# A change to a kernel

A Trainium2 kernel in raw Bass. Each change is traced through the code before it is run; then its result is given, and at the end why.

## The inputs

From the reference program:

~~~python
D_MODEL = 1024
BATCH = 1
SEQ = 1024
DEPTH = 2
DEC_BATCH = 1
DEC_SEQ = 32
PAST_LEN = 512
CHUNK = 64
N_EVEN = (DEPTH + 1) // 2
N_ODD = DEPTH // 2
SSM_WIDTH = D_MODEL // 2
SSM_GROUP = 16
SSM_GROUPS = SSM_WIDTH // SSM_GROUP
SSM_STATE = 64
DT_MIN = 1e-3
DT_MAX = 1e-1
HEAD_DIM = 64
N_HEADS = (D_MODEL // 2) // HEAD_DIM
N_KV_HEADS = 2
GQ = N_HEADS // N_KV_HEADS
WINDOW = 128
WINDOW_CHUNKS = WINDOW // CHUNK
ROPE_THETA = 10000.0
EVEN_IN = SSM_WIDTH + (N_HEADS + 2 * N_KV_HEADS) * HEAD_DIM
CONV_WIDTH = 3
N_MEM = 256
X_HEADS = 4
X_HEAD_DIM = D_MODEL // X_HEADS
D_FF = 2816
EPS = 1e-6
NEG = -1e30
kernel_name = 'hybrid_s5_swa_shortconv_stream_step'
F32 = jnp.float32
~~~

The reference program's inputs, by name, type and shape:

~~~text
x_prompt: float32 [1, 1024, 1024]
x_sample: float32 [1, 32, 1024]
mem_prompt: float32 [1, 256, 1024]
cache_win_k: float32 [1, 1, 128, 2, 64]
cache_win_v: float32 [1, 1, 128, 2, 64]
state_ssm_re: float32 [1, 1, 32, 64]
state_ssm_im: float32 [1, 1, 32, 64]
state_conv_mix: float32 [1, 1, 2, 1024]
state_conv_ffn: float32 [2, 1, 2, 2816]
cache_mem_k: float32 [2, 1, 256, 4, 256]
cache_mem_v: float32 [2, 1, 256, 4, 256]
norm_mix: float32 [2, 1024]
norm_xattn: float32 [2, 1024]
norm_ffn: float32 [2, 1024]
norm_final: float32 [1024]
w_in_even: float32 [1, 1024, 1280]
w_out_even: float32 [1, 1024, 1024]
ssm_a_re: float32 [1, 32, 64]
ssm_a_im: float32 [1, 32, 64]
ssm_log_dt: float32 [1, 32, 64]
ssm_b_re: float32 [1, 32, 64, 16]
ssm_b_im: float32 [1, 32, 64, 16]
ssm_c_re: float32 [1, 32, 16, 64]
ssm_c_im: float32 [1, 32, 16, 64]
ssm_d: float32 [1, 32, 16]
w_glu: float32 [1, 512, 512]
attn_sinks: float32 [1, 8]
w_in_odd: float32 [1, 1024, 3072]
conv_mix_w: float32 [1, 3, 1024]
w_out_odd: float32 [1, 1024, 1024]
xattn_wq: float32 [2, 1024, 1024]
xattn_wkv: float32 [2, 1024, 2048]
xattn_wo: float32 [2, 1024, 1024]
ffn_w_up: float32 [2, 1024, 5632]
ffn_conv_w: float32 [2, 3, 2816]
ffn_w_down: float32 [2, 2816, 1024]
~~~

## The kernel

This version passes the check below. Parts that the changes do not touch are left out, as marked.

~~~python
from contextlib import ExitStack
import numpy as np
import concourse.bass as bass
from concourse import mybir
F32, F32R, I32 = mybir.dt.float32, mybir.dt.float32r, mybir.dt.int32
ALU = mybir.AluOpType
ACT = mybir.ActivationFunctionType
AX = mybir.AxisListType
P = 128
D, KT = 1024, 8
SEQ, DEC = 1024, 32
NCH, CW = 3, 354
TW = NCH * CW
S0 = TW - DEC
# ... lines 15 to 17 left out
CK, NCK = 8, SEQ // 8
CC = NCK + 1 + DEC // CK
NEG = -1e30
BLK = 1024
VALUE_BANKS = ((4, 5), (0, 3))
PHASES = [("kv", 32, 32), ("inp", 10, 16), ("outb", 4, 16), ("glu", 2, 4), ("outa", 4, 16), ("x0", 16, 40), ("f0", 66, 132),
          ("c1", 32, 56), ("x1", 16, 40), ("f1", 66, 132)]
N0, T0 = {}, {}
_n = _t = 0
for _name, _b, _tl in PHASES:
    N0[_name], T0[_name] = _n, _t
    _n, _t = _n + _b, _t + _tl
NBLOCKS, NTILES = _n, _t
# ... lines 31 to 33 left out
for _name, _w in [("g_mix0", 8), ("g_x0", 8), ("g_f0", 8), ("g_mix1", 8), ("g_x1", 8), ("g_f1", 8), ("g_fin", 8),
                  ("cm_w", 24), ("cm_s", 16), ("cf_w0", 66), ("cf_s0", 44), ("cf_w1", 66), ("cf_s1", 44),
                  ("sink", 8), ("a_re", 16), ("a_im", 16), ("log_dt", 16), ("h0_re", 16), ("h0_im", 16)]:
# ... lines 37 to 43 stand in the diff
        self.sem, self.n = sem, len(names)
        self.k = {x: i + 1 for i, x in enumerate(names)}
    def at(self, name, i=0):
        return self.sem, i * self.n + self.k[name]
GAIN = {"inp": "g_mix0", "x0": "g_x0", "f0": "g_f0", "c1": "g_mix1", "x1": "g_x1", "f1": "g_f1", "fin": "g_fin"}
QSLOT = {"k": 0, "q0": 1, "q1": 0, "q2": 1, "q3": 0}
# ... lines 50 to 56 left out
def build(nc, a):
    with ExitStack() as ctx:
        cursor = [16512]
        def place(name, shape, dt=F32, offset=None):
            size = (4 * int(np.prod(shape[1:])) + 31) // 32 * 32
            if offset is None:
                offset = cursor[0]
                cursor[0] += size
            return nc.alloc_sbuf_tensor_at(name, shape, dt, offset=(offset + 31) // 32 * 32)
# ... lines 66 to 68 left out
            def put(name, shape, dt=F32):
                t = place(name, shape, dt, offset=pos[0])
                pos[0] += (4 * int(np.prod(shape[1:])) + 31) // 32 * 32
                assert pos[0] <= limit, (name, pos[0] - limit)
                return t
            return put
        def sem(name):
            return ctx.enter_context(nc.semaphore(name))
        X = place("X", [P, KT, TW])
        xh_off = cursor[0]
# ... lines 79 to 81 left out
        WR = place("WR", [P, 2, BLK])
# ... lines 83 to 87 left out
        HL = place("HL", [P, 2, TW], F32R)
        hh_end = cursor[0]
        rstd_off = cursor[0]
        RSTD = place("RSTD", [P, TW])
        LNV = place("LNV", [P, TW])
        COL = place("COL", [P, NCOL])
        IDENT = place("IDENT", [P, P])
        ONES = place("ONES", [P, P])
        EPSC = place("EPSC", [P, 1])
        RHO8 = place("RHO8", [P, 16])
        SMALL = place("SMALL", [P, 64])
        arena, end = cursor[0], 229344
        put = region(arena, end)
        MR = put("MR", [P, KT, NMEM])
        MH = put("MH", [P, KT, NMEM], F32R)
        ML = put("ML", [P, KT, NMEM], F32R)
# ... lines 104 to 109 stand in the diff
        T1, T2 = put("T1", [P, 16, 8, 16]), put("T2", [P, 16, 8, 16])
        T3 = place("T3", [P, 16, 8, 16], offset=xh_off + 4 * 4 * 2048)
        BTP = put("BTP", [P, 2, 16, P])
        KR = put("KR", [P, 512])
# ... lines 114 to 116 left out
        CRD, NCID = put("CRD", [P, 16, 32]), put("NCID", [P, 16, 32])
# ... lines 118 to 121 left out
        put = region(hh_off, hh_end)
        ERP, EIP = put("ERP", [P, 16, NCK + 1]), put("EIP", [P, 16, NCK + 1])
        put = region(arena, end)
        UJ = put("UJ", [P, 4, CK, CC])
        Q = put("Q", [P, 4, TW])
        KB = put("KB", [P, 1408])
# ... lines 128 to 130 left out
        ROT = put("ROT", [P, P])
        vtt_off = arena + 4 * (4 * CK * CC + 4 * TW + 2 * 1408 + 2 * 64 + 3 * 256 + P)
        VTT = put("VTT", [P, TW])
        KS = place("KS", [P, 512], offset=vtt_off)
        QS = put("QS", [P, 4, P])
        OS = put("OS", [P, 512])
        put = region(hh_off, hh_end)
        COS, SIN = put("COS", [P, TW]), put("SIN", [P, TW])
        QR = put("QR", [P, 2, TW])
        UG = place("UG", [P, 32, CC], offset=arena)
        SB = place("SB", [P, 2, 8, 256], offset=wh_off)
        PT = place("PT", [P, 8, 2, P], offset=rstd_off)
        put = region(xh_off, x_end)
        BT = put("BT", [P, 2, 16, P])
# ... lines 145 to 151 stand in the diff
        GY = place("GY", [P, 4, TW], offset=hh_off)
        put = region(arena + 4 * 4 * CK * CC, end)
        GH, GL = put("GH", [P, 4, TW], F32R), put("GL", [P, 4, TW], F32R)
        put = region(arena, end)
        SQ = put("SQ", [P, 2, TW])
        XQ = place("XQ", [P, 2, TW], offset=arena)
        XQH, XQL = put("XQH", [P, 2, TW], F32R), put("XQL", [P, 2, TW], F32R)
        KX = put("KX", [P, 2, 2, NMEM])
        KXH, KXL = put("KXH", [P, 2, 2, NMEM], F32R), put("KXL", [P, 2, 2, NMEM], F32R)
        VX = put("VX", [P, 2, 2, 2, P])
        VXH, VXL = put("VXH", [P, 2, 2, 2, P], F32R), put("VXL", [P, 2, 2, 2, P], F32R)
        PX = put("PX", [P, 3, NMEM])
        NX = put("NX", [P, 3, 4])
        put = region(arena + (2 * 4 * TW + 31) // 32 * 32, end)
# ... lines 166 to 174 left out
        def col(name, j=0, w=1):
            c = COLS[name][0] + j
            return COL[:, c:c + w]
        def kv_slot(s):
            return (WR[:, s, :], WH[:, s, :], WL[:, s, :]) if s < 2 else (WX[:, s - 2, :], WHX[:, s - 2, :], WLX[s - 2][:])
# ... lines 180 to 186 left out
        w_raw = [sem("w_raw_even"), sem("w_raw_odd")]
        kv_raw = [sem(f"kv_raw{x}") for x in range(4)]
        w_hi, w_lo = sem("w_hi"), sem("w_lo")
        tile_done = sem("tile_done")
# ... lines 191 to 193 left out
        par_ld, par_vec, par_pe, par_dma, par_act = (sem("par_" + x) for x in ("loads", "vec", "pe", "dma", "act"))
        x_ld, ready = sem("x_load"), sem("constants_ready")
# ... lines 196 to 202 stand in the diff
            n_rs[q] = sem(f"norm_{q}_rstd")
        add = {q: sem(f"add_{q}") for q in ADDS}
        names = []
        for x in INP:
# ... lines 207 to 212 left out
            elif x != "VT":
                names += [x]
        ivec = Steps(sem("inp_vec"), names)
# ... lines 216 to 224 stand in the diff
        ssm_ld, cm_ld = sem("ssm_loads"), sem("ssm_cm_load")
        ssm_v, ssm_copy = sem("ssm_v"), sem("ssm_v_copied")
        ssm_rot, ssm_scan = sem("ssm_rotation"), sem("ssm_scan")
        ssm_y, ssm_act = sem("ssm_y"), sem("ssm_y_copied")
        y_out, y_in, small_out = sem("y_to_dram"), sem("y_back"), sem("new_state_out")
# ... lines 230 to 232 left out
        glu_vec = Steps(sem("glu_vec"), ["z"] + [f"bl{j}" for j in four] + [f"gl{j}" for j in four]
                        + [s + str(j) for j in four for s in ("mul", "lo")])
# ... lines 235 to 242 left out
            xp[l] = Steps(sem(f"x{l}_pe"), skew(lambda k: [("S", 0), ("T", 2)] + [("Vs", 4)] * (k == 4) + [("Va", 8)] * (k == 8), 11, ["Vb0"]))
# ... lines 244 to 258 left out
        fin = sem("fin_y")
        mark = {"H": 26, "S": 30}
        block = ctx.enter_context(nc.Block())
        @block.vector
        def _(dv):
            def chain(s):
                count = [0]
                def do(ins):
                    count[0] += 1
                    ins.then_inc(s, 1)
                    dv.wait_ge(s, count[0])
                    return count[0]
                do.count = count
                return do
# ... lines 273 to 382 left out
            mark["P"] = do(dv.tensor_tensor(PI[:], PI[:], T1[:], ALU.add))
# ... lines 384 to 388 left out
            do(dv.tensor_tensor(T2[:], T2[:], T3[:], ALU.add))
            mark["C"] = do(dv.tensor_scalar(T2[:], T2[:], -1.0, None, ALU.mult))
# ... lines 391 to 396 stand in the diff
                                        op0=ALU.mult, op1=ALU.subtract).then_inc(n_lo[q], 1)
            def last_adds(ph, first_tile, nxt):
                for m in range(KT + 1):
                    if m < KT:
                        dv.wait_ge(tile_done, first_tile + m)
                        dv.wait_ge(add[ph], ADDS[ph] - 2 * KT + m + 1)
# ... lines 403 to 409 stand in the diff
            dv.wait_ge(kv_copy, 32)
            dv.wait_ge(tile_done, N0["inp"])
# ... lines 412 to 418 left out
            for j, x in enumerate(INP):
                ps = pset(j % 2)
                if x != "VT":
                    dv.wait_ge(tile_done, T0["inp"] + j + 1)
# ... lines 423 to 425 left out
                if x in ("k", "q0", "q1", "q2", "q3"):
                    if x == "q1":
                        dv.wait_ge(*ivec.at("rotS_k"))
                    if x in ("q2", "q3"):
                        dv.wait_ge(*ivec.at({"q2": "rot_q0", "q3": "rot_q1"}[x]))
                    dv.tensor_tensor(tiled(QR[:, QSLOT[x], :]), ps, tiled(RSTD[:]), ALU.mult).then_inc(ivec.sem, 1)
                elif x == "v":
# ... lines 433 to 438 stand in the diff
                    dv.tensor_copy(UJ[:, t, :, 0:NCK], LNV[:, 0:SEQ].rearrange("p (c j) -> p j c", j=CK)).then_inc(ivec.sem, 1)
                    dv.tensor_copy(UJ[:, t, :, NCK + 1:CC], LNV[:, S0:TW].rearrange("p (c j) -> p j c", j=CK)).then_inc(ivec.sem, 1)
                elif x[0] == "R":
# ... lines 442 to 447 left out
                    dv.wait_ge(*ivec.at("cos_" + y))
                    if y == "k":
                        dv.tensor_tensor(KB[:, P:P + SEQ], LNV[:, 0:SEQ], qr[:, 0:SEQ], ALU.add).then_inc(ivec.sem, 1)
# ... lines 451 to 466 stand in the diff
                if values:
                    nj = P if scores else DEC
                    dv.wait_ge(*aa_act.at("esink", j))
# ... lines 470 to 484 left out
                if values:
                    dv.wait_ge(*ab_pe.at("PV", j))
                    dv.wait_ge(*ab_vec.at("rec", j))
                    for g in range(2):
                        dv.tensor_tensor(OS[0:nj, :].rearrange("p (j g d) -> p j g d", j=4, g=2)[:, :, g, :],
                                         PS[0:nj, 6:8, :].rearrange("p b (j g d) -> p (b j) g d", j=2, g=2)[:, :, g, 64 * g:64 * g + 64],
                                         SMX[0:nj, z, 48:56].rearrange("p (j g) -> p j g", g=2)[:, :, g].unsqueeze(2).to_broadcast([nj, 4, 64]),
# ... lines 492 to 513 stand in the diff
            dv.wait_ge(ssm_rot, mark["S"])
            dv.memset(GY[:, :, SEQ:S0], 0.0).then_inc(glu_vec.sem, 1)
# ... lines 516 to 737 left out
        def _(pe):
# ... lines 739 to 753 left out
            def block_b(n, s, marks, H=HH, L=HL, k0=0):
                pe.wait_ge(w_lo, n + 1)
                for o in range(4):
# ... lines 757 to 759 left out
                    for k in range(2):
                        wh, wl = lhs(k)
                        for c in range(NCH):
                            mm = mms(PS[:, 3 * (o % 2) + c, 0:CW], wh, wl, chunk(H[:, k0 + k, :], c), chunk(L[:, k0 + k, :], c),
# ... lines 764 to 770 stand in the diff
                    pe.matmul(PS[:, 6 + c % 2, 0:CW], ONES[:], chunk(RSTD[:], c), start=True, stop=True).then_inc(n_tot[q], 1)
# ... lines 772 to 823 left out
            for j, x in enumerate(INP):
# ... lines 825 to 834 left out
                elif x[0] == "R":
# ... lines 836 to 838 left out
                    for c in range(NCH):
                        mm = pe.matmul(PS[:, 3 * s + c, 0:CW], ROT[:], chunk(QR[:, QSLOT[x[1:]], :], c), start=True, stop=True)
                    mm.then_inc(tile_done, 1)
                else:
                    tile_a(n, n % 2, s, split="inp" if j == 0 else None)
# ... lines 844 to 859 stand in the diff
                if not (isinstance(k, int) and k == 1):
                    pe.wait_ge(*ab_act.at("YB", k - 2))
                    pe.nop(nofuse=True)
                for b in range(4):
                    if b >= 2:
                        pe.wait_ge(*ab_act.at(("PTa", "PTb")[b - 2], j))
                        pe.nop(nofuse=True)
                    for h in (2 * b, 2 * b + 1):
                        for kt in range(2):
                            mm = pe.transpose(PS[:, 4 + b % 2, ((h % 2) * 2 + kt) * P:((h % 2) * 2 + kt) * P + nj],
                                              SB[0:nj, z, h, kt * P:(kt + 1) * P], IDENT[0:nj, 0:nj])
                    mm.then_inc(ab_pe.sem, 1)
                pe.wait_ge(*ab_vec.at("PTd", j))
                for h in range(8):
                    for kt in range(2):
                        mm = pe.matmul(PS[0:nj, 6 + h // 4, h % 4 * P:h % 4 * P + P], PT[:, h, kt, 0:nj], vb(kt),
                                       start=(kt == 0), stop=(kt == 1), skip_group_check=True)
                mm.then_inc(ab_pe.sem, 1)
                pe.wait_ge(*ab_vec.at("OS", j))
                for c in range(4):
                    mm = pe.transpose(PS[:, 4, c * P:c * P + nj], OS[0:nj, c * P:(c + 1) * P], IDENT[0:nj, 0:nj])
                mm.then_inc(ab_pe.sem, 1)
            def values(k):
                if isinstance(k, int):
                    return lambda kt: VB[:, k + kt, :]
# ... lines 885 to 893 stand in the diff
                    if k >= 4:
                        pe.wait_ge(ssm_copy, k - 3)
                    for q in range(2):
                        mm = pe.matmul(PS[64 * q:64 * q + 64, 4 + k % 4, 0:CC], BT[:, ri, t, 64 * q:64 * q + 64], UG[:, 2 * t + q, :],
# ... lines 898 to 928 stand in the diff
            for o in range(4):
# ... lines 930 to 941 left out
            for b in range(4):
                block_b(n + b, b % 2, [(add["out"], 16 + 4 * b + o - 1) if 4 * b + o >= 2 else glu_act.at(f"sig{2 + o}") for o in range(4)],
                        H=XH, L=XL, k0=4 + 2 * (b // 2))
# ... lines 945 to 1008 left out
                def queries(nb):
                    for s in (0, 1):
                        pe.wait_ge(w_lo, nb + (s + 1))
                        pe.wait_ge(add["out" if l == 0 else "c1"], 31 + s)
                        tile_a(0, s, s, wait_lo=False, split=q if s == 0 else None)
                        if s == 0:
                            norm_total(q)
# ... lines 1016 to 1091 left out
        def _(sp):
# ... lines 1093 to 1095 left out
            def block_at(n):
                return a["w"][bass.ds(n, 1)].rearrange("o p n -> (o p) n")
            for s in range(4):
# ... lines 1099 to 1115 stand in the diff
            sp.wait_ge(outs, 16 * KT)
        @block.gpsimd
        def _(pool):
            def lo_block(n, s):
                pool.wait_ge(w_hi, n + 1)
# ... lines 1121 to 1127 stand in the diff
                    pool.wait_ge(n_sum[q], m)
                    pool.tensor_tensor(RSTD[:], RSTD[:], sq, ALU.add).then_inc(n_sum[q], 1)
            done = [0]
            def blocks(upto):
                lo, hi = done[0] // 2, upto // 2
                with pool.Fori(lo, hi) as i:
                    for s in (0, 1):
                        lo_block(i * 2 + s, s)
                done[0] = upto
            with pool.Fori(0, N0["inp"] // 4) as i:
                for s in range(4):
# ... lines 1139 to 1149 stand in the diff
                ins.then_inc(ssm_rot, 1)
                pool.wait_ge(ssm_rot, rot[0])
            rot = [0]
# ... lines 1153 to 1155 left out
            for lo, w, so in segments:
                hr, hi = HR[:, :, lo:lo + w], HI[:, :, lo:lo + w]
# ... lines 1158 to 1176 left out
            do(pool.tensor_copy(HR[:, :, NCK + 1], col("h0_re", 0, 16)))
            do(pool.tensor_copy(HI[:, :, NCK + 1], col("h0_im", 0, 16)))
# ... lines 1179 to 1209 left out
        def _(act):
            def hi_block(n, s):
                act.wait_ge(w_raw[s], (n - s) * 8 + (16 - 8 * N0["inp"]))
                act.activation(WH[:, s, :], WR[:, s, :], ACT.Copy).then_inc(w_hi, 1)
            def step(n, s, tiles):
                act.wait_ge(tile_done, tiles)
# ... lines 1216 to 1225 stand in the diff
                for c in range(NCH):
                    act.wait_ge(n_tot[q], c + 1)
# ... lines 1228 to 1237 left out
            def kv_block(part, q, s):
# ... lines 1239 to 1243 left out
                if part % 2 == 0:
                    act.activation(KVS[:, part % 2, bass.ds(q * 4 + (s - 8 * part), 1), :].rearrange("p o m -> p (o m)"),
                                   PS[:, 3 * (s % 2), 0:NMEM], ACT.Copy).then_inc(kv_copy, 1)
                elif s % 2:
                    for mt in range(2):
# ... lines 1249 to 1271 stand in the diff
                act.dma_start(t[:], a[nm]).then_inc(par_ld, 16)
            for part in range(4):
# ... lines 1274 to 1282 left out
                else:
                    for s in range(4):
                        kv_block(3, 6, s)
                    parameters()
                    act.wait_ge(ready, 2)
# ... lines 1288 to 1294 stand in the diff
                act.wait_ge(kv_copy, 8 * part + 8)
                act.dma_start(a["memkv"][part], KVS[:, part % 2].rearrange("p b m -> p (b m)")).then_inc(kv_out[part], 16)
            act.dma_start(COS[:], a["cos"]).then_inc(mix_ld, 16)
            act.dma_start(SIN[:], a["sin"]).then_inc(mix_ld, 16)
            for m in range(4, KT):
# ... lines 1300 to 1305 stand in the diff
            act.dma_start(VB[:, 9, :], a["past_v"]).then_inc(mix_ld, 16)
            n = N0["inp"]
            for j, x in enumerate(INP):
# ... lines 1309 to 1314 left out
                if x == "VT":
                    s = j % 2
                    act.wait_ge(tile_done, T0["inp"] + j + 1)
# ... lines 1318 to 1349 stand in the diff
                    for b, nm in enumerate(("PTa", "PTb")):
                        act.wait_ge(*ab_pe.at(nm, j))
                        act.activation(PT[:, 2 * b:2 * b + 2, :, 0:nj], PS[:, 4 + b, :].rearrange("p (h k q) -> p h k q", h=2, k=2)[:, :, :, 0:nj],
                                       ACT.Copy).then_inc(ab_act.sem, 1)
                if then:
                    stage(k + 1, then)
                if scores:
                    act.wait_ge(*aa_vec.at("ds", k))
                    for h in range(8):
                        act.activation(SB[0:nq, s, h, :], SB[0:nq, s, h, :], ACT.Exp, bias=SMX[0:nq, s, 8 + h:9 + h],
                                       accum_out=SMX[0:nq, s, 16 + h:17 + h]).then_inc(aa_act.sem, 1)
                    act.activation(SMX[0:nq, s, 24:32], SMX[0:nq, s, 40:48], ACT.Exp).then_inc(aa_act.sem, 1)
                if values:
                    act.wait_ge(*ab_pe.at("OT", j))
                    act.nop(nofuse=True)
                    act.activation(Q[:, :, S0:TW] if not scores else queries(j), PS[:, 4, :].rearrange("p (j q) -> p j q", j=4)[:, :, 0:nj],
                                   ACT.Copy).then_inc(ab_act.sem, 1)
            act.wait_ge(*ivec.at("rot_q3"))
# ... lines 1368 to 1387 stand in the diff
            act.wait_ge(*ab_pe.at("PTd", 8))
            for s in (0, 1):
                hi_block(N0["outb"] + s, s)
            for g in range(32):
# ... lines 1392 to 1405 stand in the diff
            for j in range(4):
                act.activation(GY[:, j, 0:SEQ].rearrange("p (c j) -> p c j", j=CK), UJ[:, j, :, 0:NCK].rearrange("p j c -> p c j"),
# ... lines 1408 to 1577 left out
def _layout(i):
# ... lines 1579 to 1588 left out
    inp = {"k": kblocks(k)[0], "v": kblocks(v)[0]}
# ... lines 1590 to 1594 left out
    blocks = []
# ... lines 1596 to 1625 left out
    def put(name, x):
        c, n = COLS[name]
        cols[:, c:c + n] = x.reshape(P, n)
    for nm, key in (("mix", "norm_mix"), ("x", "norm_xattn"), ("f", "norm_ffn")):
# ... lines 1630 to 1638 left out
    for nm, key in (("a_re", "ssm_a_re"), ("a_im", "ssm_a_im"), ("log_dt", "ssm_log_dt")):
# ... lines 1640 to 1659 left out
    rot = np.zeros((P, P), np.float32)
# ... lines 1661 to 1664 left out
    mask = np.full((P, 3, 256), NEG, np.float32)
# ... lines 1666 to 1670 left out
    return {
        "w": w, "cols": cols, "x": x, "memT": np.ascontiguousarray(feat(f["mem_prompt"][0])), "smemkv": np.stack(smem),
# ... lines 1673 to 1686 stand in the diff
    nc = _bacc.Bacc("TRN2", target_bir_lowering=False, num_devices=1)
    arrays = {f"in_{k}": np.ascontiguousarray(v) for k, v in _layout(inputs).items()}
# ... lines 1689 to 1710 left out
    return tuple(np.ascontiguousarray(x) for x in out)
~~~

## The check

Each version is built for the chip and then run in the instruction-level simulator with its race detector on. The run must end, and the outputs must be finite and agree with the reference within bounds. A version can fail by a data race, a semaphore race, a deadlock, NaN or inf, wrong values, a read of memory that it has not written, or a refusal by the build. The simulator fills memory that was never written with NaN and refuses most reads of bytes that still belong to an earlier tile.

## Change 1, to the kernel above

~~~diff
--- before.py
+++ after.py
@@ -37,7 +37,7 @@
     COLS[_name] = (_c, _w)
     _c += _w
 NCOL = _c
-INP = ["k", "v", "Rk", "u0", "VT", "u1", "u2", "u3", "q0", "q1", "Rq0", "q2", "Rq1", "q3", "Rq2", "Rq3"]
+INP = ["k", "v", "Rk", "q0", "VT", "q1", "Rq0", "q2", "Rq1", "q3", "Rq2", "u0", "Rq3", "u1", "u2", "u3"]
 INP_BLOCKS = [x for x in INP if x[0] != "R" and x != "VT"]
 class Steps:
     def __init__(self, sem, names):
@@ -104,6 +104,7 @@
         KVS = put("KVS", [P, 2, KT, NMEM])
         WX = place("WX", [P, 2, BLK], offset=arena)
         WHX = put("WHX", [P, 2, BLK], F32R)
+        SQT = put("SQT", [P, TW // 2])
         WLX = [put("WLX0", [P, BLK], F32R), place("WLX1", [P, BLK], F32R, offset=rstd_off + 4 * TW)]
         put = region(xh_off, x_end)
         PR, PI = put("PR", [P, 16, 8, 16]), put("PI", [P, 16, 8, 16])
@@ -145,7 +146,7 @@
         ER, EI = put("ER", [P, 16, NCK + 1]), put("EI", [P, 16, NCK + 1])
         HR, HI = put("HR", [P, 16, CC + 1]), put("HI", [P, 16, CC + 1])
         TM = put("TM", [P, 32, P])
-        CM = place("CM", [P, 2, 16, P], offset=xh_off)
+        CM = [place("CM0", [P, 32, P], offset=xh_off), place("CM1", [P, 32, P], offset=xh_off + 4 * 32 * P)]
         TMR = place("TMR", [P, CK, 512], offset=hh_off)
         put = region(hh_off, hh_end)
         S1, S2 = put("S1", [P, 16, NCK + DEC // CK]), put("S2", [P, 16, NCK + DEC // CK])
@@ -196,7 +197,7 @@
         NORMS = ["inp", "x0", "f0", "c1", "x1", "f1", "fin"]
         n_act, n_sum, n_lo, n_tot, n_rs = {}, {}, {}, {}, {}
         for q in NORMS:
-            n_act[q] = Steps(sem(f"norm_{q}_act"), [s + str(m) for m in range(KT) for s in (["sq", "hi"] if q != "fin" else ["sq"])])
+            n_act[q] = Steps(sem(f"norm_{q}_act"), [s + str(m) for m in range(KT) for s in ({"inp": ["hi"], "fin": ["sq"]}.get(q, ["sq", "hi"]))])
             n_sum[q] = sem(f"norm_{q}_sum")
             n_lo[q] = sem(f"norm_{q}_lo")
             n_tot[q] = sem(f"norm_{q}_total")
@@ -216,9 +217,10 @@
         iact = Steps(sem("inp_act"), ["VTa", "VTb"])
         zeroed, tm_made = sem("mixer_zeroed"), sem("tm_made")
         mix_ld, uj_out, ug_in = sem("mix_loads"), sem("u_to_dram"), sem("u_by_group")
-        aa_act = Steps(sem("scores_act"), ["QS", "KSa", "KSb"] + [f"exp{h}" for h in range(8)] + ["esink"])
+        aq = Steps(sem("scores_staged"), ["QS", "KSa", "KSb"])
+        aa_act = Steps(sem("scores_act"), [f"exp{h}" for h in range(8)] + ["esink"])
         aa_vec = Steps(sem("scores_vec"), ["s0", "s1", "s2", "s3", "max", "maxs", "neg", "ds"])
-        aa_pe = Steps(sem("scores_pe"), ["S"])
+        aa_pe = Steps(sem("scores_pe"), ["S0", "S1", "S2", "S3"])
         ab_act = Steps(sem("values_act"), ["PTa", "PTb", "YB"])
         ab_vec = Steps(sem("values_vec"), ["sum", "rec", "PTc", "PTd", "OSa", "OS"])
         ab_pe = Steps(sem("values_pe"), ["PTa", "PTb", "PTc", "PTd", "PV", "OT"])
@@ -391,6 +393,14 @@
             dv.wait_ge(par_kr, 1)
             do(dv.tensor_copy(KR[:], PS[:, 1, :]))
             mark["K"] = do(dv.tensor_tensor(KR[0:16, :], KR[0:16, :], DD[:], ALU.add))
+            do = chain(n_sum["inp"])
+            dv.wait_ge(x_ld, 16 * KT)
+            for m in range(KT):
+                for h in (slice(0, TW // 2), slice(TW // 2, TW)):
+                    do(dv.tensor_tensor(SQT[:] if m else RSTD[:, h], X[:, m, h], X[:, m, h], ALU.mult))
+                    if m:
+                        do(dv.tensor_tensor(RSTD[:, h], RSTD[:, h], SQT[:], ALU.add))
+            mark["inp"] = do.count[0]
             def norm_lo(q, m):
                 dv.wait_ge(*n_act[q].at(f"hi{m}"))
                 dv.scalar_tensor_tensor(out=XL[:, m, :], in0=X[:, m, :], scalar=col(GAIN[q], m), in1=XH[:, m, :].bitcast(F32),
@@ -403,7 +413,7 @@
                         dv.tensor_tensor(tiled(X[:, m, :]), tiled(X[:, m, :]), pset(m % 2), ALU.add).then_inc(add[ph], 1)
                     if m >= 1 and nxt != "fin":
                         norm_lo(nxt, m - 1)
-            dv.wait_ge(par_dma, 16 * 20)
+            dv.wait_ge(par_dma, 16 * 26)
             zero = chain(zeroed)
             for m in range(KT):
                 norm_lo("inp", m)
@@ -433,6 +443,10 @@
                     dv.tensor_tensor(tiled(VTT[:]), ps, tiled(RSTD[:]), ALU.mult).then_inc(ivec.sem, 1)
                 elif x[0] == "u":
                     t = int(x[1])
+                    if t == 1:
+                        dv.wait_ge(small_out, 64)
+                        dv.wait_ge(tile_done, T0["inp"] + INP.index("VT") + 1)
+                        mark["KS"] = zero(dv.memset(KS[:], 0.0))
                     dv.wait_ge(*(ivec.at("rotS_k") if t == 0 else ivec.at(f"u{t - 1}S")))
                     dv.tensor_tensor(tiled(LNV[:]), ps, tiled(RSTD[:]), ALU.mult).then_inc(ivec.sem, 1)
                     dv.wait_ge(*ivec.at(x))
@@ -451,16 +465,13 @@
                         dv.tensor_tensor(KB[:, 1280:1312], LNV[:, S0:TW], qr[:, S0:TW], ALU.add).then_inc(ivec.sem, 1)
                     else:
                         dv.tensor_tensor(dst, dst, qr, ALU.add).then_inc(ivec.sem, 1)
-            dv.wait_ge(small_out, 64)
-            dv.wait_ge(tile_done, T0["outb"])
-            mark["KS"] = zero(dv.memset(KS[:], 0.0))
             def att(k, s, nq=P, kind=1, values=True, scores=True):
                 j, z, nj = k - 1, 1 - s, P
                 if scores:
-                    dv.wait_ge(*aa_pe.at("S", k))
                     if not (isinstance(k, int) and k < 2):
                         dv.wait_ge(*ab_pe.at("PTd", k - 2))
                     for b in range(4):
+                        dv.wait_ge(*aa_pe.at(f"S{b}", k))
                         dv.scalar_tensor_tensor(out=SB[0:nq, s, 2 * b:2 * b + 2, :], in0=PS[0:nq, b, :].rearrange("p (h k) -> p h k", h=2),
                                                 scalar=0.125, in1=MASK[0:nq, kind, :].unsqueeze(1).to_broadcast([nq, 2, 256]),
                                                 op0=ALU.mult, op1=ALU.add).then_inc(aa_vec.sem, 1)
@@ -492,22 +503,22 @@
                                          ALU.mult).then_inc(ab_vec.sem, 1)
             att(0, 0, kind=0, values=False)
             att(1, 1)
+            att(2, 0)
             dv.memset(HR[:, :, 0], 0.0).then_inc(ssm_scan, 1)
             dv.memset(HI[:, :, 0], 0.0).then_inc(ssm_scan, 1)
             for k in range(32):
                 dv.wait_ge(ssm_v, k + 1)
                 dv.tensor_copy((HR, HI)[k % 2][:, k // 2, 1:CC + 1], PS[:, 4 + k % 4, 0:CC]).then_inc(ssm_copy, 1)
-            with dv.Fori(1, 3) as i:
-                att(i * 2, 0)
-                att(i * 2 + 1, 1)
+            for k in (3, 4, 5):
+                att(k, k % 2)
             dv.wait_ge(ssm_rot, 12)
-            for lo, w, init in ((1, NCK, None), (NCK + 2, DEC // CK, ("h0_re", "h0_im"))):
-                for t in range(16):
-                    for s, h, nm in ((S1, HR, 0), (S2, HI, 1)):
-                        dv.tensor_tensor_scan(h[:, t, lo:lo + w], RHO8[:, t:t + 1].to_broadcast([P, w]), s[:, t, 0 if init is None else NCK:][:, 0:w],
-                                              col(init[nm], t) if init else 0.0, ALU.mult, ALU.add).then_inc(ssm_scan, 1)
-            att(6, 0)
-            att(7, 1)
+            for half in range(2):
+                for lo, w, init in ((1, NCK, None), (NCK + 2, DEC // CK, ("h0_re", "h0_im"))):
+                    for t in range(8 * half, 8 * half + 8):
+                        for s, h, nm in ((S1, HR, 0), (S2, HI, 1)):
+                            dv.tensor_tensor_scan(h[:, t, lo:lo + w], RHO8[:, t:t + 1].to_broadcast([P, w]), s[:, t, 0 if init is None else NCK:][:, 0:w],
+                                                  col(init[nm], t) if init else 0.0, ALU.mult, ALU.add).then_inc(ssm_scan, 1)
+                att(6 + half, half)
             att(8, 0, nq=DEC, kind=2)
             att(9, 1, scores=False)
             dv.wait_ge(*ab_act.at("YB", 8))
@@ -764,7 +775,7 @@
                                      k == 0, k == 1)
                     mm.then_inc(tile_done, 1)
             def norm_total(q):
-                pe.wait_ge(n_sum[q], KT)
+                pe.wait_ge(n_sum[q], mark.get(q, KT))
                 for c in range(NCH):
                     if c == 2:
                         pe.wait_ge(n_rs[q], 1)
@@ -844,16 +855,16 @@
                     n += 1
                     if j == 0:
                         norm_total("inp")
-            pe.wait_ge(*ivec.at("rot_q3"))
+            pe.wait_ge(*ivec.at("u3"))
             def att(k, s, nq=P, values=True, scores=True, vb=None):
                 j, z, nj = k - 1, 1 - s, P if scores else DEC
                 if scores:
-                    pe.wait_ge(*aa_act.at("KSb", k))
+                    pe.wait_ge(*aq.at("KSb", k))
                     if not (isinstance(k, int) and k == 0):
                         pe.wait_ge(*aa_vec.at("s3", j))
                     for h in range(4):
                         mm = pe.matmul(PS[0:nq, h, :], QS[:, h, 0:nq], KS[:], start=True, stop=True)
-                    mm.then_inc(aa_pe.sem, 1)
+                        mm.then_inc(aa_pe.sem, 1)
                 if not values:
                     return
                 pe.wait_ge(*aa_act.at("exp7", j))
@@ -885,9 +896,10 @@
                 return lambda kt: VB[:, bass.ds(k + kt, 1), :].rearrange("p o d -> p (o d)")
             att(0, 0, values=False)
             att(1, 1, vb=values(0))
+            att(2, 0, vb=values(1))
             pe.wait_ge(ssm_ld, 64)
             pe.wait_ge(ug_in, 128)
-            pe.wait_ge(*ab_act.at("YB", 0))
+            pe.wait_ge(*ab_act.at("YB", 1))
             for t in range(16):
                 for ri in range(2):
                     k = 2 * t + ri
@@ -898,31 +910,26 @@
                                        start=True, stop=True)
                     mm.then_inc(ssm_v, 1)
             pe.wait_ge(ssm_copy, 32)
-            with pe.Fori(1, 3) as i:
-                att(i * 2, 0, vb=values(i * 2 - 1))
-                att(i * 2 + 1, 1, vb=values(i * 2))
-            att(6, 0, vb=values(5))
-            att(7, 1, vb=values(6))
+            for k in range(3, 8):
+                att(k, k % 2, vb=values(k - 1))
             att(8, 0, nq=DEC, vb=values(7))
             att(9, 1, scores=False, vb=values(9))
             pe.wait_ge(ssm_rot, mark["H"])
-            pe.wait_ge(cm_ld, 16)
+            pe.wait_ge(cm_ld, 32)
             pe.wait_ge(tm_made, 1)
             pe.wait_ge(*ab_act.at("YB", 8))
             for g in range(32):
-                t, q = g // 2, g % 2
-                b = g % 8
+                t, b = g // 2, g % 8
                 if g >= 8:
                     pe.wait_ge(ssm_act, g - 7)
-                r = slice(64 * q, 64 * q + 64)
                 o = PS[:, b, 0:CC]
                 pe.matmul(o, TM[:, g, :], UG[:, g, :], start=True, stop=False)
-                pe.matmul(o, CM[r, 0, t, :], HR[r, t, 0:CC], start=False, stop=False)
-                pe.matmul(o, CM[r, 1, t, :], HI[r, t, 0:CC], start=False, stop=True).then_inc(ssm_y, 1)
+                pe.matmul(o, CM[0][:, g, :], HR[:, t, 0:CC], start=False, stop=False)
+                pe.matmul(o, CM[1][:, g, :], HI[:, t, 0:CC], start=False, stop=True).then_inc(ssm_y, 1)
             pe.wait_ge(ssm_act, 32)
-            pe.wait_ge(*glu_vec.at("bl3"))
             n = N0["outb"]
             for b in range(4):
+                pe.wait_ge(*glu_vec.at(f"bl{2 * (b // 2) + 1}"))
                 block_b(n + b, b % 2, [(add["out"], max(4 * b + o - 1, 1)) if 4 * b + o >= 2 else (ssm_act, 32) for o in range(4)],
                         H=XH, L=XL, k0=2 * (b // 2))
             n = N0["glu"]
@@ -1099,17 +1106,64 @@
                 if s == 2:
                     sp.wait_ge(mem_lo, 1)
                 sp.dma_start(kv_slot(s)[0], a["w"][s]).then_inc(kv_raw[s], 16)
-            with sp.Fori(1, N0["inp"] // 4) as i:
-                for s in range(4):
-                    sp.wait_ge(w_lo, i * 4 + (s - 3))
-                    sp.dma_start(kv_slot(s)[0], block_at(i * 4 + s)).then_inc(kv_raw[s], 16)
+            def pair_rows(ri, q, g):
+                return a["cm"][64 * q:64 * q + 64, ri].rearrange("p (t g m) -> p t g m", t=16, g=2)[:, :, g, :]
+            def kv_stream(lo, hi):
+                with sp.Fori(lo, hi) as i:
+                    for s in range(4):
+                        sp.wait_ge(w_lo, i * 4 + (s - 3))
+                        sp.dma_start(kv_slot(s)[0], block_at(i * 4 + s)).then_inc(kv_raw[s], 16)
+            kv_stream(1, 3)
+            for ri in range(2):
+                for q in range(2):
+                    sp.dma_start(pair_rows(ri, q, 1 - q), a["zeros"][0:64].rearrange("p (t m) -> p t m", t=16)).then_inc(par_dma, 16)
+            for part in (range(0, 4), range(4, CK - 1)):
+                kv_stream(3 + 2 * (part.start // 4), 5 + 2 * (part.start // 4))
+                for j in part:
+                    r = 16 * (7 - j)
+                    sp.dma_start(a["tm"][0:r, j, :], a["zeros"][0:r, 0:512]).then_inc(par_dma, 16)
+            kv_stream(7, N0["inp"] // 4)
             for s in (0, 1):
                 sp.wait_ge(w_lo, N0["inp"] - 3 + s)
                 sp.dma_start(WR[:, s, :], a["w"][N0["inp"] + s]).then_inc(w_raw[s], 16)
-            with sp.Fori(N0["inp"] // 2 + 1, NBLOCKS // 2) as i:
-                for s in (0, 1):
-                    sp.wait_ge(w_lo, i * 2 + (s - 1))
-                    sp.dma_start(WR[:, s, :], block_at(i * 2 + s)).then_inc(w_raw[s], 16)
+            sp.wait_ge(par_vec, mark["C"])
+            for d, t in ((a["er"], ERP), (a["ei"], EIP)):
+                sp.dma_start(d, t[:]).then_inc(par_dma, 16)
+            for ri, t in enumerate((T1, T2)):
+                for q in range(2):
+                    sp.dma_start(pair_rows(ri, q, q), t[64 * q:64 * q + 64].rearrange("p t j h -> p t (j h)")).then_inc(par_dma, 16)
+            sp.wait_ge(par_vec, mark["K"])
+            for j in range(CK):
+                r = 16 * (7 - j)
+                sp.dma_start(a["tm"][r:P, j, :], KR[0:P - r, :]).then_inc(par_dma, 16)
+            sp.wait_ge(par_act, 8)
+            sp.dma_start(a["bt"], BTP[:]).then_inc(par_dma, 16)
+            def stream(lo, hi):
+                with sp.Fori(lo // 2, hi // 2) as i:
+                    for s in (0, 1):
+                        sp.wait_ge(w_lo, i * 2 + (s - 1))
+                        sp.dma_start(WR[:, s, :], block_at(i * 2 + s)).then_inc(w_raw[s], 16)
+            stream(N0["inp"] + 2, N0["outb"] + 2)
+            sp.wait_ge(tile_done, T0["outb"])
+            for t, nm in ((BT, "bt"), (ER, "er"), (EI, "ei"), (TMR, "tm")):
+                if nm == "tm":
+                    sp.wait_ge(*ivec.at("rot_q3"))
+                sp.dma_start(t[:], a[nm]).then_inc(ssm_ld, 16)
+            sp.wait_ge(*ivec.at("u3S"))
+            sp.dma_start(a["uj"].rearrange("(t g) c j k -> (g c) t (j k)", g=8), UJ[:].rearrange("p t j c -> p t (j c)")).then_inc(uj_out, 16)
+            sp.wait_ge(uj_out, 16)
+            for r in range(CK):
+                sp.dma_start(UG[16 * (7 - r):16 * (7 - r) + 16, :, :], a["uj"].rearrange("g c j k -> j c g k")[r]).then_inc(ug_in, 16)
+            sp.wait_ge(ssm_v, 32)
+            sp.dma_start(CM[0][:].rearrange("p g m -> p (g m)"), a["cm"][:, 0]).then_inc(cm_ld, 16)
+            sp.wait_ge(ssm_rot, 24)
+            sp.dma_start(CM[1][:].rearrange("p g m -> p (g m)"), a["cm"][:, 1]).then_inc(cm_ld, 16)
+            sp.wait_ge(ssm_act, 32)
+            for j in range(CK):
+                sp.dma_start(a["yj"].rearrange("g c j k -> j c g k")[j], UG[16 * j:16 * j + 16, :, :]).then_inc(y_out, 16)
+            sp.wait_ge(y_out, 16 * CK)
+            sp.dma_start(UJ[:].rearrange("p t j c -> p t (j c)"), a["yj"].rearrange("(t g) c j k -> (g c) t (j k)", g=8)).then_inc(y_in, 16)
+            stream(N0["outb"] + 2, NBLOCKS)
             for m in range(KT):
                 sp.wait_ge(fin, m + 1)
                 sp.dma_start(a["y"][:, m, :], X[:, m, :]).then_inc(outs, 16)
@@ -1121,7 +1175,7 @@
                 pool.tensor_tensor(WL[:, s, :], WR[:, s, :], WH[:, s, :].bitcast(F32), ALU.subtract).then_inc(w_lo, 1)
             def sum_squares(q, m):
                 pool.wait_ge(*n_act[q].at(f"sq{m}"))
-                sq = QR[:, m % 2, :] if q == "inp" else SQ[:, m % 2, :]
+                sq = SQ[:, m % 2, :]
                 if m == 0:
                     pool.tensor_copy(RSTD[:], sq).then_inc(n_sum[q], 1)
                 else:
@@ -1139,11 +1193,7 @@
                     pool.wait_ge(w_hi, i * 4 + (s + 1))
                     raw, h, l = kv_slot(s)
                     pool.tensor_tensor(l, raw, h.bitcast(F32), ALU.subtract).then_inc(w_lo, 1)
-            for m in range(KT):
-                sum_squares("inp", m)
-                if m == 1:
-                    done[0] = N0["inp"]
-                    blocks(N0["inp"] + 2)
+            done[0] = N0["inp"]
             blocks(N0["outb"])
             def do(ins):
                 rot[0] += 1
@@ -1216,10 +1266,10 @@
                 hi_block(n + 2, s)
             def norm_tile(q, m, x_final):
                 act.wait_ge(*x_final)
-                if m >= 2:
-                    act.wait_ge(n_sum[q], m - 1)
-                sq = QR[:, m % 2, :] if q == "inp" else SQ[:, m % 2, :]
-                act.activation(sq, X[:, m, :], ACT.Square).then_inc(n_act[q].sem, 1)
+                if q != "inp":
+                    if m >= 2:
+                        act.wait_ge(n_sum[q], m - 1)
+                    act.activation(SQ[:, m % 2, :], X[:, m, :], ACT.Square).then_inc(n_act[q].sem, 1)
                 if q != "fin":
                     act.activation(XH[:, m, :], X[:, m, :], ACT.Copy, scale=col(GAIN[q], m)).then_inc(n_act[q].sem, 1)
             def rstd(q):
@@ -1249,23 +1299,10 @@
                         act.activation(KVS[:, part % 2, bass.ds(q * 4 + (s - 1 - 8 * part), 2), mt * P:(mt + 1) * P],
                                        PS[:, VALUE_BANKS[s // 2][mt], 0:256].rearrange("p (b c) -> p b c", b=2), ACT.Copy).then_inc(kv_copy, 1)
             def parameters():
-                act.wait_ge(par_vec, mark["C"])
-                act.dma_start(a["er"], ERP[:]).then_inc(par_dma, 16)
-                act.dma_start(a["ei"], EIP[:]).then_inc(par_dma, 16)
-                act.dma_start(a["cm"][:, 0], T1[:].rearrange("p t j h -> p (t j h)")).then_inc(par_dma, 16)
-                act.dma_start(a["cm"][:, 1], T2[:].rearrange("p t j h -> p (t j h)")).then_inc(par_dma, 16)
                 for k in range(8):
                     act.wait_ge(par_pe, k + 1)
                     act.activation(BTP[:, k // 4, 4 * (k % 4):4 * (k % 4) + 4, :].rearrange("p t c -> p (t c)"),
                                    PS[:, 6 + k % 2, :], ACT.Copy).then_inc(par_act, 1)
-                act.wait_ge(par_act, 8)
-                act.dma_start(a["bt"], BTP[:]).then_inc(par_dma, 16)
-                act.wait_ge(par_vec, mark["K"])
-                for j in range(8):
-                    r = 16 * (7 - j)
-                    act.dma_start(a["tm"][r:P, j, :], KR[0:P - r, :]).then_inc(par_dma, 16)
-                    if r:
-                        act.dma_start(a["tm"][0:r, j, :], a["zeros"][0:r, :]).then_inc(par_dma, 16)
             for s in range(4):
                 kv_hi(s, 0)
             for t, nm in ((BR, "b_re"), (BI, "b_im"), (CR, "c_re"), (CI, "c_im"), (DD, "d_diag")):
@@ -1288,7 +1325,7 @@
                     for s in range(4):
                         kv_block(3, 7, s)
                         if s == 1:
-                            act.wait_ge(par_dma, 16 * 20)
+                            act.wait_ge(par_dma, 16 * 26)
                         if s % 2:
                             for m in (s - 1, s):
                                 norm_tile("inp", m, (x_ld, 16 * KT))
@@ -1300,6 +1337,7 @@
                 norm_tile("inp", m, (x_ld, 16 * KT))
             for s in kv_out:
                 act.wait_ge(s, 16)
+            act.wait_ge(n_sum["inp"], mark["inp"])
             act.dma_start(ROT[:], a["rot"]).then_inc(mix_ld, 16)
             act.dma_start(MASK[:], a["mask"]).then_inc(mix_ld, 16)
             act.dma_start(KB[:, 1152:1280], a["past_k"]).then_inc(mix_ld, 16)
@@ -1318,32 +1356,24 @@
                     act.wait_ge(zeroed, mark["Z"])
                     act.activation(VB[:, 1:9, :].rearrange("p (b s) c -> p b (s c)", b=2), PS[:, 3 * s:3 * s + 2, :], ACT.Copy).then_inc(iact.sem, 1)
                     act.activation(VB[0:DEC, 10, :], PS[0:DEC, 3 * s + 2, 0:P], ACT.Copy).then_inc(iact.sem, 1)
-                if x == "u1":
+                if x == "q1":
                     act.wait_ge(*ivec.at("rotS_k"))
                     act.dma_start(a["k_new"][:, 0:P], KB[:, 1024:1152]).then_inc(small_out, 16)
                     act.dma_start(a["k_new"][:, P:P + DEC], KB[:, 1280:1312]).then_inc(small_out, 16)
                     act.dma_start(a["v_new"][:, 0:P], VTT[:, SEQ - P:SEQ]).then_inc(small_out, 16)
                     act.dma_start(a["v_new"][:, P:P + DEC], VTT[:, S0:TW]).then_inc(small_out, 16)
-                if x == "q1":
-                    act.wait_ge(*ivec.at("u3S"))
-                    act.dma_start(a["uj"].rearrange("(t g) c j k -> (g c) t (j k)", g=8), UJ[:].rearrange("p t j c -> p t (j c)")).then_inc(uj_out, 16)
-                if x == "q2":
-                    act.wait_ge(uj_out, 16)
-                    for r in range(CK):
-                        act.dma_start(UG[16 * (7 - r):16 * (7 - r) + 16, :, :],
-                                      a["uj"].rearrange("g c j k -> j c g k")[r]).then_inc(ug_in, 16)
             def queries(k, nq=P):
                 cols = slice(S0, TW) if isinstance(k, int) and k == 8 else slice(k * P, k * P + P) if isinstance(k, int) else bass.ds(k * P, P)
                 return Q[:, :, cols]
             def stage(k, nq=P):
                 if not (isinstance(k, int) and k == 0):
-                    act.wait_ge(*aa_pe.at("S", k - 1))
+                    act.wait_ge(*aa_pe.at("S3", k - 1))
                     act.nop(nofuse=True)
-                act.activation(QS[:, :, 0:nq], queries(k), ACT.Copy).then_inc(aa_act.sem, 1)
+                act.activation(QS[:, :, 0:nq], queries(k), ACT.Copy).then_inc(aq.sem, 1)
                 for g in range(2):
                     r = slice(64 * g, 64 * g + 64)
                     act.activation(KS[r, 256 * g:256 * g + 256], KB[r, 1152:1408] if nq < P else KB[r, k * P:k * P + 256] if isinstance(k, int)
-                                   else KB[r, bass.ds(k * P, 256)], ACT.Copy).then_inc(aa_act.sem, 1)
+                                   else KB[r, bass.ds(k * P, 256)], ACT.Copy).then_inc(aq.sem, 1)
             def att(k, s, nq=P, values=True, scores=True, then=P):
                 j, z, nj = k - 1, 1 - s, P if scores else DEC
                 if values:
@@ -1368,20 +1398,14 @@
             act.wait_ge(*iact.at("VTb"))
             act.wait_ge(zeroed, mark["KS"])
             stage(0)
-            act.wait_ge(tile_done, T0["outb"])
-            for t, nm in ((BT, "bt"), (ER, "er"), (EI, "ei"), (TMR, "tm")):
-                act.dma_start(t[:], a[nm]).then_inc(ssm_ld, 16)
             att(0, 0, values=False)
             att(1, 1)
+            att(2, 0)
             act.wait_ge(ssm_ld, 64)
             act.activation(TM[:].rearrange("p g (j h) -> p j g h", j=CK), TMR[:].rearrange("p j (g h) -> p j g h", g=32),
                            ACT.Copy).then_inc(tm_made, 1)
-            act.wait_ge(ssm_v, 32)
-            act.dma_start(CM[:].rearrange("p r t m -> p r (t m)"), a["cm"]).then_inc(cm_ld, 16)
-            with act.Fori(1, 3) as i:
-                att(i * 2, 0)
-                att(i * 2 + 1, 1)
-            att(6, 0)
+            for k in range(3, 7):
+                att(k, k % 2)
             att(7, 1, then=DEC)
             att(8, 0, nq=DEC, then=0)
             att(9, 1, scores=False, then=0)
@@ -1392,14 +1416,10 @@
                 act.wait_ge(ssm_y, 1 + g)
                 act.activation(UG[:, g, :], PS[:, g % 8, 0:CC], ACT.Copy).then_inc(ssm_act, 1)
             act.wait_ge(ssm_act, 32)
-            for j in range(CK):
-                act.dma_start(a["yj"].rearrange("g c j k -> j c g k")[j], UG[16 * j:16 * j + 16, :, :]).then_inc(y_out, 16)
             act.wait_ge(ssm_rot, mark["S"])
             for j in range(4):
                 act.activation(XH[:, j, :], Q[:, j, :], ACT.Copy).then_inc(glu_act.sem, 1)
             act.dma_start(a["ssm_new"], SMALL[:]).then_inc(small_out, 16)
-            act.wait_ge(y_out, 16 * CK)
-            act.dma_start(UJ[:].rearrange("p t j c -> p t (j c)"), a["yj"].rearrange("(t g) c j k -> (g c) t (j k)", g=8)).then_inc(y_in, 16)
             act.wait_ge(*glu_vec.at("bl3"))
             act.wait_ge(y_in, 16)
             n = N0["outb"]
@@ -1673,14 +1693,14 @@
         "past_k": f["cache_win_k"][0, 0].reshape(128, P).T, "past_v": f["cache_win_v"][0, 0].reshape(128, P),
         "b_re": state(f["ssm_b_re"][0]), "b_im": state(f["ssm_b_im"][0]),
         "c_re": cstate(f["ssm_c_re"][0]), "c_im": cstate(f["ssm_c_im"][0]), "d_diag": dd.reshape(16, 512),
-        "ident": np.eye(P, dtype=np.float32), "zeros": np.zeros((P, 512), np.float32), "rot": rot, "mask": mask,
+        "ident": np.eye(P, dtype=np.float32), "zeros": np.zeros((P, 2048), np.float32), "rot": rot, "mask": mask,
         "cos": np.tile(np.cos(ang.astype(np.float64)).astype(np.float32), (4, 1)),
         "sin": np.tile(np.sin(ang.astype(np.float64)).astype(np.float32), (4, 1)),
     }
 _OUTS = {"y": (P, KT, TW), "memkv": (4, P, 2048), "k_new": (P, P + DEC), "v_new": (P, P + DEC), "ssm_new": (P, 64),
          "st_f0": (P, 4, FT), "st_f1": (P, 4, FT), "st_c1": (P, 4, KT)}
 _SCRATCH = {"uj": (32, 16, CK, CC), "yj": (32, 16, CK, CC), "bt": (P, 2, 16, P), "er": (P, 16, NCK + 1), "ei": (P, 16, NCK + 1),
-            "cm": (P, 2, 2048), "tm": (P, CK, 512)}
+            "cm": (P, 2, 4096), "tm": (P, CK, 512)}
 def kernel(**inputs):
     import concourse.bacc as _bacc
     from concourse.bass_utils import run_bass_kernel_spmd as _run
~~~

### Trace

1. Hunks in order.
 - `INP` is reordered: q and R tiles come first, u0 is at j=11, u1 to u3 at 13 to 15.
 - `SQT` is added to the arena; `CM` becomes `CM[0]`, `CM[1]`; `n_act["inp"]` keeps only `hi`.
 - `aq` is split from `aa_act`; `aa_pe` has S0 to S3.
 - VectorE sums the "inp" squares into `RSTD`; `par_dma` goes from 20 to 26 DMAs; `mark["KS"]` moves into u1.
 - Attention loops are unrolled and att(2) moves before the ssm work; the scans are split in halves.
 - PE uses `CM[ri][:, g, :]` on all partitions; the outb GEMM waits per pair of `bl`.
 - SP takes over some of the DMAs that ACT issued; Pool and ACT lose the "inp" squares.
 - `parameters()` keeps only the BTP copies; DRAM `zeros` and `cm` grow.

2. `SQT` space. The visible pieces of the region are MR, MH, ML 3 x 8192, KVS 16384, WHX 8192, SQT 2124 rounded to 2144, WLX0 4096: 55392 bytes. With XH, XL, WH, WL, HH taken at the obvious sizes, the arena starts near 171584, leaving 57760 to 229344. It fits by about 2.3 KiB, though lines 79 to 87 are not fully printed.

3. Does `SQT` collide? It covers arena bytes 49152 to 51296. ROT lies at 48864 to 49376 and VTT starts at 49376. ACT's `act.wait_ge(n_sum["inp"], mark["inp"])` precedes the ROT load, and VTT is a later VectorE write. The chain count is 2 + 7 x 4 = 30, each op waited on, and PE waits `mark.get(q, KT)` = 30 before reading RSTD. WLX1 begins at LNV, past RSTD. These orders hold.

4. `par_dma`: zero halves of cm 4, zero rows of tm 7 (j = 0..6), er and ei 2, T1/T2 4, tm rows 8, bt 1. Total 26, equal to `16 * 26` on both waiters. The tm row sets 0:r and r:P are disjoint, and the `pair_rows(ri, q, 1 - q)` and `(ri, q, q)` sets are disjoint.

5. SP order. `kv_stream` covers i = 1,2; 3,4; 5,6; 7, which is blocks 4 to 31. Blocks 32, 33 wait `w_lo` 29 and 30. Then `stream(34, 44)` loads 34 to 43, the first waiting `w_lo` 33. ACT stalls at `par_dma` only after the four `kv_block(3, 7, s)` began; SP needs `w_lo` 30, whose hi halves should be issued one round earlier (body unprinted). No cycle is visible. Later `stream(44, NBLOCKS)` follows y_in, which needs no block from 44 up.

6. INP order. QR slots: q1 waits `rotS_k`, q2 waits `rot_q0` (Rq0 at j=6, q2 at 7), q3 waits `rot_q1` (8 before 9). Each wait names an earlier tile, so no self-wait. KS over VTT: `small_out` 64 comes from q1's four DMAs at j=5, and VT is tile 4; both precede u1 at 13. PE's PSUM handover lines 825 to 838 are left out, so the Rq0-after-VT handover stays undecided.

7. Attention. `aq` gets 3 increments per k and `aa_act` 9, matching their step lists. PE writes bank h and increments; VectorE waits `S{b}` before reading bank b, so PE is on a different bank. `stage` waits S3 before rewriting QS and KS. The ssm matmuls in banks 4 to 7 wait `YB` at 1, the release after att(2). SB over WH and WL follows the last tile through VectorE's tile wait.

8. CM overlays. CM0 covers BT at 0 to 16384 and is loaded after `ssm_v` 32. CM1 covers 16384 to 32768, that is ER and most of EI, and is loaded after `ssm_rot` 24; with H = 26 and the two h0 copies last, 24 looks like the end of the ER/EI reads. Pool's `ssm_scan` waits are left out; a wait on the full 66 is unaffected by the new scan order.

9. Waits that went with the removed block in `parameters()`. The old body opened with `act.wait_ge(par_vec, mark["C"])`, then DMAs, then the loop `act.wait_ge(par_pe, k + 1)` and `act.activation(BTP[...], PS[:, 6 + k % 2, :], ...)`. The wait moved to SP in front of `sp.dma_start(d, t[:])`; ACT's copies now wait only on `par_pe`.
 What shares BTP's bytes? From `put = region(xh_off, x_end)`: PR 0 to 8192, PI to 16384, T1 to 24576, T2 to 32768, BTP 32768 to 49152. `T3 = place(..., offset=xh_off + 4 * 4 * 2048)` starts at 32768 and ends at 40960. T3 is therefore the first half of BTP.

10. Who touches T3 last? `do(dv.tensor_tensor(T2[:], T2[:], T3[:], ALU.add))` is the op just before `mark["C"]`, after `mark["P"]`. BTP copies k = 0 to 3 write ri = 0, bytes 32768 to 40960: exactly T3.
 Does `par_pe` imply C? PE's transposes supply BTP from the B-side values, completed at `mark["P"] = do(... PI ...)`. A separate mark P is useful only if a waiter starts before C, and that is most naturally PE's transpose. PE's lines 772 to 823 are left out, so this is an inference, but the printed code offers no other order between VectorE's T3 accesses and ACT's BTP writes: `act.wait_ge(ready, 2)` comes after `parameters()`, and the overview page of the Trainium skill says engines synchronise only through semaphores.

11. Remaining. GEMM outb: b = 0, 1 read XH/XL tiles 0, 1 under bl1, and b = 2, 3 read 2, 3 under bl3. PSUM is released by `ssm_act` 32. The SP's TMR load waits `rot_q3`, which ends the COS/SIN/QR use. UG over UJ waits `uj_out`. BTP's DMA waits `par_act` 8.

12. Weighing. The one order that was dropped without replacement is ACT's C wait before BTP overwrites T3, in bytes that VectorE writes and reads after mark P. If PE waits only for P, the race detector should report VectorE against ACT on those bytes, early in the run, before any value can be compared. The doubt is the unseen PE wait; the unprinted PSUM handover and Pool's scan wait are lesser doubts. The forecast is a data race.

Verdict before the run: it fails with a data race (chance of passing: 30 in 100).

### Result

The version passed the check.

## Why change 1 passed

A near version failed with a data race:

~~~text
RaceCondition: Single-core race (core 0)
WRITE(ROT_102) without proper synchronization with prior op READ(SQT_71) which is DVE instruction #217, but this WRITE is only synchronized with DVE instructions through #187. The current op is SDMA packets on HWDGE queue of Activation (qActDynamicHW) engines 0,1,2,3,4,5,6,7,8,9,10,11,12,13,14,15 (#19 on engine 0).
Prior Instruction I-585 : DVE TensorTensor wait:S[norm_inp_sum]>=29 out=[dt.float32@RSTD_57_set+531:[[1062, 128], [1, 531]]] in=[dt.float32@RSTD_57_set+531:[[1062, 128], [1, 531]], dt.float32@SQT_71_set:[[531, 128], [1, 531]]] op=AluOpType.add  update:S[norm_inp_sum]++1
[cut]
~~~

From that version to this one (the hunks that bear on the fault; 13 others are left out):

~~~diff
--- before.py
+++ after.py
@@ -1329,4 +1338,5 @@
             for s in kv_out:
                 act.wait_ge(s, 16)
+            act.wait_ge(n_sum["inp"], mark["inp"])
             act.dma_start(ROT[:], a["rot"]).then_inc(mix_ld, 16)
             act.dma_start(MASK[:], a["mask"]).then_inc(mix_ld, 16)
~~~

The change could most easily have broken at the new scratch `SQT`. Recounted in bytes from `arena`, `SQT` occupies 49152 to 51276, padded to 51296. `ROT` occupies 48864 to 49376, because `vtt_off` adds 4 × 12344 = 49376 and `ROT` takes the 512 bytes before it. The two share 49152 to 49376.

VectorE reads `SQT` in the new square sums, while ACT later loads `ROT` by DMA. The line that keeps this right is `act.wait_ge(n_sum["inp"], mark["inp"])`, placed just before that load. The chain does 2 + 7 × 4 = 30 increments, so the wait covers the last read.

The near version lacks that line. Its message names this pair: the write of `ROT_102` against the read of `SQT_71` by DVE instruction #217, whose own wait is `norm_inp_sum` at 29, so it is the thirtieth operation. The DMA was ordered only through #187, exactly 30 instructions earlier. The `kv_out` waits alone therefore did not cover the sums. The rule, that engines synchronise only through semaphores, is a skill page's.

The kernel before the change has no `SQT`, so its `ROT` load faced no such reader.

On a chip. No chip run of this version is shown, and a pass in the simulator leaves that open.

The trace in hindsight. Step 10 went wrong, and step 12 built the forecast on it. The overlap in step 9 is real: `T3` and the first half of `BTP` share bytes, and the explicit wait for `mark["C"]` left ACT. Step 10 then assumed that `par_pe` follows only `mark["P"]`, from "A separate mark P is useful only if a waiter starts before C". A mark's name does not show who waits on it, and PE's wait is among lines left out.

The pass shows that the checker saw an order between those accesses; which line gives it is not printed. Likely PE's own wait on VectorE reaches C before the transposes; not run. What the printed code supports is an undecided question, not a dropped order.

Step 3 had the deciding risk and closed it correctly. The counts in steps 3, 4 and 7 (30, 26 and 3 plus 9) recount correctly. Step 5 misread one place: ACT's `par_dma` wait stands under `if s == 1`, so ACT stalls after two of the four `kv_block(3, 7, s)` calls, not after all four began; its finding of no cycle still agrees with the run, which ended.

To carry over. When a new scratch tile is placed over bytes that a later DMA loads, compute both byte ranges and check that the issuing queue waits for the scratch's last reader. When a direct wait is removed, do not call its order lost while the producer of the remaining wait is unseen.
